# Spreading the inverse softmax sums in forgetting attention through hi/lo diagonal matrices, with the output tiles packed as two 64-partition halves

A Trainium2 kernel in raw Bass, reviewed for correctness before it was run.

## The reference

~~~python
import math
import jax, jax.numpy as jnp
from jax import lax
import numpy as np
D_MODEL = 1024
BATCH = 1
SEQ = 2048
DEPTH = 1
EPS = 1e-6
GLA_HEADS = 4
GLA_DK = 48
GLA_DV = 96
GLA_QK_WIDTH = GLA_HEADS * GLA_DK
GLA_WIDTH = GLA_HEADS * GLA_DV
GLA_RANK = 16
GLA_GATE_NORM = 16.0
GLA_CHUNK = 64
FOX_HEADS = 6
FOX_DH = 64
FOX_WIDTH = FOX_HEADS * FOX_DH
FOX_BLOCK = 128
MEM_LEN = 256
MEM_HEADS = 4
MEM_DH = 64
MEM_WIDTH = MEM_HEADS * MEM_DH
MIX_WIDTH = GLA_WIDTH + FOX_WIDTH + MEM_WIDTH
IN_SPLITS = (GLA_QK_WIDTH, GLA_QK_WIDTH, GLA_WIDTH, GLA_RANK, GLA_WIDTH,
             FOX_WIDTH, FOX_WIDTH, FOX_WIDTH, FOX_HEADS, FOX_WIDTH,
             MEM_WIDTH, MEM_WIDTH)
IN_COLS = sum(IN_SPLITS)
kernel_name = "hymba_gla_fox_memory_block"
def rmsnorm(x, g):
    xf = x.astype(jnp.float32)
    y = xf * lax.rsqrt(jnp.mean(xf * xf, axis=-1, keepdims=True) + EPS)
    return (y * g.astype(jnp.float32)).astype(x.dtype)
def gla_chunked(q, k, v, log_a):
    B, T, H, K = q.shape
    V = v.shape[-1]
    C = GLA_CHUNK
    N = T // C
    f32 = jnp.float32
    def chunks(a):
        return a.astype(f32).reshape(B, N, C, H, -1).transpose(1, 0, 3, 2, 4)
    qc = chunks(q) * (K ** -0.5)
    kc, vc, gc = chunks(k), chunks(v), chunks(log_a)
    b = jnp.cumsum(gc, axis=3)
    b_last = b[:, :, :, -1:, :]
    q_dec = qc * jnp.exp(b)
    k_dec = kc * jnp.exp(-b)
    k_to_end = kc * jnp.exp(b_last - b)
    causal = jnp.tril(jnp.ones((C, C), f32))
    attn = jnp.einsum('nbhck,nbhsk->nbhcs', q_dec, k_dec) * causal
    o_intra = jnp.einsum('nbhcs,nbhsv->nbhcv', attn, vc)
    kv_chunk = jnp.einsum('nbhsk,nbhsv->nbhkv', k_to_end, vc)
    decay_chunk = jnp.exp(b_last[:, :, :, 0, :])
    def step(S, inp):
        kv_n, dec_n = inp
        return dec_n[..., None] * S + kv_n, S
    _, S_prev = lax.scan(step, jnp.zeros((B, H, K, V), f32), (kv_chunk, decay_chunk))
    o_inter = jnp.einsum('nbhck,nbhkv->nbhcv', q_dec, S_prev)
    o = (o_intra + o_inter).transpose(1, 0, 3, 2, 4).reshape(B, T, H, V)
    return o
def fox_attention(q, k, v, log_f):
    B, T, H, D = q.shape
    nb = T // FOX_BLOCK
    scale = D ** -0.5
    c = jnp.cumsum(log_f.astype(jnp.float32), axis=1).transpose(0, 2, 1)
    kh = k.transpose(0, 2, 1, 3)
    vh = v.transpose(0, 2, 1, 3)
    q_blocks = q.transpose(0, 2, 1, 3).reshape(B, H, nb, FOX_BLOCK, D).transpose(2, 0, 1, 3, 4)
    c_blocks = c.reshape(B, H, nb, FOX_BLOCK).transpose(2, 0, 1, 3)
    starts = jnp.arange(nb, dtype=jnp.int32) * FOX_BLOCK
    key_pos = jnp.arange(T, dtype=jnp.int32)
    def one_block(args):
        qb, cb, start = args
        s = jnp.einsum('bhqd,bhkd->bhqk', qb, kh).astype(jnp.float32) * scale
        s = s + cb[..., :, None] - c[..., None, :]
        q_pos = start + jnp.arange(FOX_BLOCK, dtype=jnp.int32)
        mask = key_pos[None, :] <= q_pos[:, None]
        p = jax.nn.softmax(jnp.where(mask, s, -jnp.inf), axis=-1)
        return jnp.einsum('bhqk,bhkd->bhqd', p.astype(vh.dtype), vh)
    out = lax.map(one_block, (q_blocks, c_blocks, starts))
    return out.transpose(1, 0, 3, 2, 4).reshape(B, T, H * D)
def memory_attention(q, mk, mv):
    B, T, H, D = q.shape
    s = jnp.einsum('bthd,bmhd->bhtm', q, mk).astype(jnp.float32) * (D ** -0.5)
    p = jax.nn.softmax(s, axis=-1)
    o = jnp.einsum('bhtm,bmhd->bthd', p.astype(mv.dtype), mv)
    return o.reshape(B, T, H * D)
def hybrid_layer(x, mem, norm_g, w_in, w_alpha_up, b_alpha, b_forget, gla_norm_g,
                 mem_norm_g, w_mem_kv, w_out):
    B, T, _ = x.shape
    h = rmsnorm(x, norm_g)
    proj = h @ w_in
    idx = [int(i) for i in np.cumsum(IN_SPLITS)[:-1]]
    (g_q, g_k, g_v, g_lr, g_gate, f_q, f_k, f_v, f_fg, f_gate,
     m_q, m_gate) = jnp.split(proj, idx, axis=-1)
    z_alpha = g_lr @ w_alpha_up + b_alpha
    log_a = jax.nn.log_sigmoid(z_alpha.astype(jnp.float32)) / GLA_GATE_NORM
    o_gla = gla_chunked(g_q.reshape(B, T, GLA_HEADS, GLA_DK),
                        g_k.reshape(B, T, GLA_HEADS, GLA_DK),
                        g_v.reshape(B, T, GLA_HEADS, GLA_DV),
                        log_a.reshape(B, T, GLA_HEADS, GLA_DK))
    o_gla = rmsnorm(o_gla, gla_norm_g).reshape(B, T, GLA_WIDTH).astype(x.dtype)
    o_gla = o_gla * jax.nn.silu(g_gate)
    log_f = jax.nn.log_sigmoid((f_fg + b_forget).astype(jnp.float32))
    o_fox = fox_attention(f_q.reshape(B, T, FOX_HEADS, FOX_DH),
                          f_k.reshape(B, T, FOX_HEADS, FOX_DH),
                          f_v.reshape(B, T, FOX_HEADS, FOX_DH), log_f)
    o_fox = o_fox.astype(x.dtype) * jax.nn.silu(f_gate)
    mkv = rmsnorm(mem, mem_norm_g) @ w_mem_kv
    M = mem.shape[1]
    mk, mv = jnp.split(mkv, 2, axis=-1)
    o_mem = memory_attention(m_q.reshape(B, T, MEM_HEADS, MEM_DH),
                             mk.reshape(B, M, MEM_HEADS, MEM_DH),
                             mv.reshape(B, M, MEM_HEADS, MEM_DH))
    o_mem = o_mem.astype(x.dtype) * jax.nn.silu(m_gate)
    mixed = jnp.concatenate([o_gla, o_fox, o_mem], axis=-1)
    return x + mixed @ w_out
def setup_inputs(seed: int = 0) -> dict:
    key = jax.random.key(seed)
    ks = jax.random.split(key, 14)
    f32 = jnp.float32
    nrm = lambda k, s: jax.random.normal(k, s, f32)
    return {
        "x": nrm(ks[0], (BATCH, SEQ, D_MODEL)),
        "mem": nrm(ks[1], (BATCH, MEM_LEN, D_MODEL)),
        "norm_g": 1.0 + 0.02 * nrm(ks[2], (DEPTH, D_MODEL)),
        "w_in": nrm(ks[3], (DEPTH, D_MODEL, IN_COLS)) * D_MODEL ** -0.5,
        "w_alpha_up": nrm(ks[4], (DEPTH, GLA_RANK, GLA_QK_WIDTH)) * GLA_RANK ** -0.5,
        "b_alpha": 0.1 * nrm(ks[5], (DEPTH, GLA_QK_WIDTH)),
        "b_forget": 2.0 + 0.5 * nrm(ks[6], (DEPTH, FOX_HEADS)),
        "gla_norm_g": 1.0 + 0.02 * nrm(ks[7], (DEPTH, GLA_DV)),
        "mem_norm_g": 1.0 + 0.02 * nrm(ks[8], (DEPTH, D_MODEL)),
        "w_mem_kv": nrm(ks[9], (DEPTH, D_MODEL, 2 * MEM_WIDTH)) * D_MODEL ** -0.5,
        "w_out": nrm(ks[10], (DEPTH, MIX_WIDTH, D_MODEL)) * MIX_WIDTH ** -0.5,
        "final_norm_g": 1.0 + 0.02 * nrm(ks[11], (D_MODEL,)),
    }
def reference(x, mem, norm_g, w_in, w_alpha_up, b_alpha, b_forget, gla_norm_g,
              mem_norm_g, w_mem_kv, w_out, final_norm_g):
    h = x
    for layer in range(DEPTH):
        h = hybrid_layer(h, mem, norm_g[layer], w_in[layer], w_alpha_up[layer],
                         b_alpha[layer], b_forget[layer], gla_norm_g[layer],
                         mem_norm_g[layer], w_mem_kv[layer], w_out[layer])
    return rmsnorm(h, final_norm_g)
_drawn_inputs = setup_inputs
def setup_inputs(seed=0):
    import zlib
    import numpy as np
    out = dict(_drawn_inputs(seed))
    spreads = {}
    factors = {'norm_g': 3.728,
     'b_alpha': 3.483,
     'gla_norm_g': 8.0,
     'mem_norm_g': 8.0,
     'final_norm_g': 2.829}
    for name, (base, spread) in spreads.items():
        noise = np.random.default_rng([zlib.crc32(name.encode()), seed]).standard_normal(out[name].shape)
        drawn = base * np.exp(spread * noise) if base else spread * noise
        out[name] = __import__('jax').numpy.asarray(drawn.astype(out[name].dtype))
    for name, factor in factors.items():
        out[name] = (out[name] * factor).astype(out[name].dtype)
    return out
~~~

## The kernel before

This version passed the check below.

Parts that the change does not touch are left out, as marked.

~~~python
import concourse.bass as bass
from concourse import mybir
from contextlib import ExitStack
F32 = mybir.dt.float32
F32R = mybir.dt.float32r
BF16 = mybir.dt.bfloat16
ALU = mybir.AluOpType
ACT = mybir.ActivationFunctionType
AX = mybir.AxisListType
P = 128
D = 1024
T = 2048
M = 256
KT = D // P
TT = T // P
EPS = 1e-6
CH = 512
NCH = T // CH
GLA_H, GLA_DK, GLA_DV, GLA_R, GLA_C, GLA_GATE = 4, 48, 96, 16, 64, 16.0
FOX_H, DH = 6, 64
MEM_H = 4
MIX_T = 8
TOK_C = FOX_H * DH + FOX_H + GLA_R
FGLR = FOX_H + GLA_R
NSPLIT, NGATE, NRAW = 8, 8, 6
NCOL = NSPLIT + NGATE + NRAW
IN = [192, 192, 384, 16, 384, 384, 384, 384, 6, 384, 256, 256]
OFF = [sum(IN[:i]) for i in range(len(IN) + 1)]
G_Q, G_K, G_V, G_LR, G_GATE, F_Q, F_K, F_V, F_FG, F_GATE, M_Q, M_GATE = OFF[:-1]
HI, LO = 0, 1
PASSES = [(HI, HI), (HI, LO), (LO, HI)]
class Scratch:
    def __init__(self, nc):
        def dram(name, shape, dt):
            return nc.dram_tensor(name, shape, dt).ap()
# ... lines 36 to 45 left out
class Pools:
# ... lines 47 to 54 left out
    def sb(self, name, shape, dt=F32, side="left"):
        return self.ctx.enter_context(self.nc.sbuf_tensor(f"{self.tag}_{name}", shape, dt, side=side))
    def ps(self, name, shape, dt=F32):
        return self.ctx.enter_context(self.nc.psum_tensor(f"{self.tag}_{name}", shape, dt))
    def sem(self, name):
        if self.cleared is None:
            return self.ctx.enter_context(self.nc.semaphore(f"{self.tag}_{name}"))
        sem = self.nc.alloc_semaphore(f"{self.tag}_{name}")
        self.cleared.append(sem)
        return sem
class Constants:
    MADE = 9
# ... lines 67 to 90 left out
def memory_keys_values(nc, scr, consts, tokens, mem, mem_norm_g, w_mem_kv):
    ident = consts.ident
    MT = M // P
    KV = 2 * MEM_H * DH
    QUARTERS = 4
    QK = KT // QUARTERS
# ... lines 97 to 240 left out
class TokenStage:
    RAW = 4
# ... lines 243 to 321 left out
def project_tokens(nc, scr, tk, hT, fglr, w_cols):
    V = FOX_H * DH
# ... lines 324 to 436 left out
class ColumnUnits:
    KINDS = ["raw"] * NRAW + ["gate"] * NGATE + ["split"] * NSPLIT
    FIRST_SPLIT = NRAW + NGATE
    UNITS = NCOL * NCH
    G0 = 34
    STEPS = T // P
    M0 = 71
    TURNS = MEM_H * NCH
# ... lines 445 to 461 left out
def columns_and_linear_attention(nc, scr, ident, gla_mask, opening, tk, hT, fglr, w_cols, b_forget, w_alpha_up, b_alpha,
                                 gla_norm_g):
    CU = ColumnUnits
    R = 8
    NS = CU.STEPS
    HB = 64
    KR = HB + GLA_DK
    W2 = 2 * GLA_DV
    GV = GLA_H * GLA_DV
    RING = 4
    PAIRS = 2
    QKW = GLA_H * GLA_DK
    Z_UNITS = {10 + 2 * g: g for g in range(NCH)}
    LR_UNIT, CLEAR_UNIT = 7, 24
    gs = 1.0 / GLA_GATE
    QT, MB = CH // P, M // P
    MSCALE = DH ** -0.5
    turns = [(2 * r + e, g) for r in range(MEM_H // 2) for g in range(NCH) for e in range(2)]
    ctx = ExitStack()
    with ctx:
# ... lines 482 to 505 left out
        with gla_ctx:
# ... lines 507 to 515 left out
            S = [[kg.sb(f"S{r}{p}", [KR, W2]) for p in range(PAIRS)] for r in range(RING)]
# ... lines 517 to 550 left out
        KV_DMAS = 16 * (4 + 5)
# ... lines 552 to 556 left out
        IN_DMAS = 16 * 5
        CLEARS = 4 + 1 + RING * PAIRS
        raw = scr.raw.rearrange("(j p) t -> j p t", p=P)
        with nc.Block() as block:
# ... lines 561 to 987 left out
            def _(dve):
# ... lines 989 to 1031 left out
                def mask(n):
# ... lines 1033 to 1035 left out
                    nc.vector.tensor_tensor(am[:, :], aps[:, :], gla_mask[:, :, :].rearrange("p h t -> p (h t)"),
                                            ALU.mult).then_inc(masked, 1)
                def normalise(n):
                    dve.wait_ge(squared, GLA_H * (n + 1))
                    nc.vector.tensor_scalar(ms[:, :], ss[:, :], 1.0 / GLA_DV, EPS, ALU.mult, ALU.add).then_inc(ms_done, 1)
                    dve.wait_ge(rstd_done, n + 1)
                    nc.vector.tensor_tensor(on[:, :].rearrange("p (h d) -> p h d", d=GLA_DV),
# ... lines 1043 to 1045 left out
                def advance_states(n):
# ... lines 1047 to 1050 left out
                    for e in range(2):
                        m = 2 * n + e
                        for p in range(PAIRS):
                            if m:
                                dve.wait_ge(state_done, 2 * PAIRS * (m - 1) + 2 * p + 2)
                            for h in range(2):
                                rows = slice(HB * h, HB * h + GLA_DK)
                                cols = slice(h * GLA_DV, (h + 1) * GLA_DV)
                                nc.vector.scalar_tensor_tensor(
                                    S[(m + 1) % RING][p][rows, cols], S[m % RING][p][rows, cols],
                                    dec[n % 2][rows, p, e:e + 1],
                                    kvps[e][rows, p * W2 + h * GLA_DV:p * W2 + (h + 1) * GLA_DV],
                                    ALU.mult, ALU.add).then_inc(state_done, 1)
                def gated(n):
                    dve.wait_ge(oT_done, n + 1)
                    dve.wait_ge(gate_ready, 3 * (n + 1))
                    if n >= 2:
                        dve.wait_ge(mix_stored[n % 2], 16 * (n // 2))
                    nc.vector.tensor_tensor(mx[n % 2][:, :, :], ots[:, 0:3 * P].rearrange("p (j t) -> p j t", t=P),
                                            gate[n % 2][:, :, :], ALU.mult).then_inc(mixed, 1)
                def evacuate(u):
                    j, c = divmod(u, NCH)
                    s = u % 2
                    if CU.KINDS[j] == "split":
# ... lines 1075 to 1077 left out
                        nc.vector.tensor_tensor(stage[s][LO][:, :].bitcast(F32R), cps[s][:, :], stage[s][HI][:, :],
                                                ALU.subtract).then_inc(evacuated, 1)
                    elif CU.KINDS[j] == "raw":
                        dve.wait_ge(projected, u + 1)
                        if u >= 2:
                            dve.wait_ge(stored[s], CU.sent_before(u))
                        nc.vector.tensor_copy(stage[s][HI][:, :], cps[s][:, :]).then_inc(evacuated, 1)
                def memory_add(t):
# ... lines 1086 to 1103 left out
                def memory_invert(t):
                    dve.wait_ge(m_expd, QT * (t + 1))
                    if t >= 2:
                        dve.wait_ge(m_normed, QT * (t - 1))
                    nc.vector.reciprocal(rinv[t % 2][:, :], rsum[t % 2][:, :]).then_inc(m_inverted, 1)
                def forget_sums():
                    dve.wait_ge(act_rows, 3)
                    nc.vector.scalar_tensor_tensor(f, f, 0.0, a, ALU.min, ALU.subtract).then_inc(dve_rows, 1)
                    dve.wait_ge(dve_rows, 2)
                    nc.vector.memset(a, -3e38).then_inc(dve_rows, 1)
                    dve.wait_ge(dve_rows, 3)
                    nc.vector.tensor_tensor_scan(f, f, a, 0.0, ALU.add, ALU.max).then_inc(dve_rows, 1)
                dve.wait_ge(rows_copied, 1)
                dve.wait_ge(bias_loaded, 16)
                nc.vector.tensor_scalar(f, f, bf[:, 0:1], None, ALU.add).then_inc(dve_rows, 1)
                for u in range(CU.UNITS):
                    if u == 2:
# ... lines 1121 to 1152 left out
            def _(pool):
                def split(j):
# ... lines 1155 to 1161 left out
                    nc.gpsimd.tensor_tensor(w[s][LO][:, :, :], w_raw[s][:, :, :], w[s][HI][:, :, :].bitcast(F32),
                                            ALU.subtract).then_inc(w_lo, 1)
                def forget_rows():
                    pool.wait_ge(rows_copied, 1)
                    pool.dma_start(scr.lr, rT[FOX_H:FGLR, :]).then_inc(rows_stored, 16)
                    pool.wait_ge(dve_rows, 4)
                    nc.gpsimd.tensor_scalar(f, f, float(R), 1.0, ALU.mult, ALU.mult).then_inc(pool_rows, 1)
                    pool.wait_ge(pool_rows, 1)
                    nc.gpsimd.tensor_copy(parts[HI][:, :], f).then_inc(pool_rows, 1)
                    pool.wait_ge(pool_rows, 2)
                    nc.gpsimd.tensor_tensor(parts[LO][:, :], f, parts[HI][:, :].bitcast(F32), ALU.subtract
                                            ).then_inc(pool_rows, 1)
                    pool.wait_ge(pool_rows, 3)
                    for i in (HI, LO):
                        pool.dma_start(scr.crow[i], parts[i][:, :].bitcast(F32)).then_inc(rows_stored, 16)
                    pool.wait_ge(rows_stored, 48)
                    for i in (HI, LO):
                        nc.gpsimd.tensor_scalar(parts[i][:, :], parts[i][:, :].bitcast(F32), -1.0, 1.0,
                                                ALU.mult, ALU.mult).then_inc(pool_rows, 1)
                    pool.wait_ge(pool_rows, 5)
                    for i in (HI, LO):
                        pool.dma_start(scr.crow[2 + i], parts[i][:, :].bitcast(F32)).then_inc(rows_stored, 16)
                    pool.wait_ge(rows_stored, 80)
                def reset_marks():
# ... lines 1186 to 1198 left out
                def rstds(n):
                    pool.wait_ge(ms_done, n + 1)
                    if n:
                        pool.wait_ge(on_done, n)
                    nc.gpsimd.tensor_tensor(rstd[:, :], ms[:, :], minus_half[:, :], ALU.pow).then_inc(rstd_done, 1)
                def gates(n):
                    if n == 0:
                        pool.wait_ge(gn_loaded, 16 * 6)
                    pool.wait_ge(gate_loaded[n % 2], 16 * (n // 2 + 1))
                    for j in range(3):
                        nc.gpsimd.tensor_scalar(gate[n % 2][:, j, :], gate[n % 2][:, j, :], gn[:, j:j + 1], 1.0,
                                                ALU.mult, ALU.mult).then_inc(gate_ready, 1)
                def decayed_keys(n):
                    pool.wait_ge(em_done, n + 1)
                    if n:
                        pool.wait_ge(attn_done, n)
                        pool.wait_ge(kT_done, n)
                    nc.gpsimd.tensor_tensor(kd[:, :, :], kk_[n % 2][:, :, :], em[:, :, :], ALU.mult).then_inc(k_decayed, 1)
                    pool.wait_ge(ee_done, n + 1)
                    nc.gpsimd.tensor_tensor(kte[:, :, :], kk_[n % 2][:, :, :], ee[:, :, :], ALU.mult).then_inc(k_decayed, 1)
                    pool.wait_ge(ep_done, n + 1)
                    if n >= 2:
# ... lines 1221 to 1225 left out
                def fill_opening():
                    pool.wait_ge(w_lo, NCOL)
                    pool.wait_ge(m_normed, QT * (CU.turn_at(CU.UNITS - 7, -2) + 1))
                    qb, kb = opening.part("qb"), opening.part("kb")
                    pool.memset(kb[half(1), :].bitcast(F32), 0.0).then_inc(opening.zeroed, 1)
# ... lines 1231 to 1241 left out
                def memory_norm(t):
                    pool.wait_ge(m_inverted, t + 1)
                    for i in range(QT):
                        nc.gpsimd.tensor_scalar(prob[t % 2][:, i, :], prob[t % 2][:, i, :], rinv[t % 2][:, i:i + 1], 1.0,
                                                ALU.mult, ALU.mult).then_inc(m_normed, 1)
                def memory_output(n):
                    pool.wait_ge(m_gate_loaded, 16 * (n + 1))
                    pool.wait_ge(m_added, 2 * (n + 1))
                    if n:
                        pool.wait_ge(m_stored, 16 * n)
                    nc.gpsimd.tensor_tensor(om[:, :], o[:, :], mgate[:, :], ALU.mult).then_inc(m_gated, 1)
                split(0)
                pool.dma_start(bf[:, :], b_forget.rearrange("a h -> h a")).then_inc(bias_loaded, 16)
# ... lines 1255 to 1287 left out
class Ring:
    def __init__(self, it, per):
        self.it, self.per = it, per
    def at(self, n):
        return self.it * self.per + n
class Opening:
    TILES = ("qa", "qb", "ka", "kb", "v")
    LOADS = 9
# ... lines 1296 to 1306 left out
class Head:
# ... lines 1308 to 1327 left out
    def fill(self, eng, c0, n):
# ... lines 1329 to 1333 left out
        eng.memset(kb[DH:DH + 4, :].bitcast(F32), 1.0).then_inc(filled, 1)
    def send(self, eng, piece, dst, src):
        eng.dma_start(dst.bitcast(F32), src).then_inc(self.loaded[piece], 16)
    def source(self, tile, part, c0, n):
        rows = slice(DH * self.e, DH * (self.e + 1))
# ... lines 1339 to 1364 left out
def forgetting_attention(nc, scr, ident, ident_b, mask, opening, first, weights_out):
    NG = T // CH
    ROUNDS = FOX_H // 2
    SCALE = DH ** -0.5
    QT = CH // P
    PT = 4
    DEPTH = PT - 1
# ... lines 1372 to 1379 left out
    keys_of = lambda g: CH * (g + 1)
    ctx = ExitStack()
    with ctx:
        k = Pools(nc, ctx, "fox")
        second = Head(nc, ctx, scr, 1)
        heads = (first, second)
        prob = [k.sb(f"prob{b}", [P, QT, T]) for b in range(2)]
        pT = [[k.sb(f"pT{b}{i}", [P, CH], F32R) for i in (HI, LO)] for b in range(PT)]
        nmax = [k.sb(f"nmax{b}", [P, CH // P, 4]) for b in range(2)]
        nm = [k.sb(f"nm{b}", [P, CH // P]) for b in range(2)]
        rsum = [k.sb(f"rsum{b}", [P, CH // P]) for b in range(2)]
        rinv = [k.sb(f"rinv{b}", [P, CH // P]) for b in range(2)]
        gate = [k.sb(f"gate{b}", [DH, CH]) for b in range(2)]
        low = k.sb("low", [DH, CH])
        scale = [k.sb(f"scale{b}", [DH, CH]) for b in range(2)]
        o = [k.sb(f"o{b}", [DH, CH]) for b in range(2)]
        om = [k.sb(f"om{b}", [DH, CH]) for b in range(2)]
        sps = [k.ps(f"sps{b}", [P, CH]) for b in range(2)]
        tps = [k.ps(f"tps{b}", [P, CH]) for b in range(3)]
        ops = [k.ps(f"ops{b}", [P, CH]) for b in range(2)]
        rps = k.ps("rps", [P, CH])
        names = ("pool_goes gate_scaled gate_loaded0 gate_loaded1 scored negated maxed expd transposed pt_hi pt_lo "
                 "weighed inverted spread low_done added scaled gated sp_goes").split()
        (pool_goes, gate_scaled, gate_loaded0, gate_loaded1, scored, negated, maxed, expd, transposed, pt_hi, pt_lo,
         weighed, inverted, spread, low_done, added, scaled, gated, sp_goes) = map(k.sem, names)
        gate_loaded, stored = (gate_loaded0, gate_loaded1), weights_out.heads_stored
        n_scores = sum(len(list(score_units(*t))) for t in turns)
        n_keys = sum(len(list(key_units(*t))) for t in turns)
        n_turns = len(turns)
        def at_turn(t):
            return (sum(len(list(score_units(*x))) for x in turns[:t]),
                    sum(len(list(key_units(*x))) for x in turns[:t]))
        def plan(t, last):
            units = list(key_units(*turns[t]))
            ahead = [] if last and t + 1 == n_turns else list(score_units(*turns[(t + 1) % n_turns]))
            done, tiles, out = 0, 0, []
            for m in range(len(units)):
# ... lines 1417 to 1420 left out
            return ahead, out
        def ends(t, m):
            return t >= 1 and m == 3
        def rounds(eng, round_):
            with eng.Fori(0, ROUNDS - 1) as r:
                round_(r, False)
            round_(ROUNDS - 1, True)
        with nc.Block() as block:
            @block.sync
            def _(sp):
                def load_gate(r, t):
                    e, g = turns[t]
                    src = scr.gates[bass.ds(r + 3, 1), DH * e:DH * (e + 1), g * CH:(g + 1) * CH]
                    sp.dma_start(gate[t % 2][:, :], src.rearrange("a p t -> (a p) t")).then_inc(gate_loaded[t % 2], 16)
                for s in range(2):
                    sp.wait_ge(opening.stored[s], ColumnUnits.sent_before(NCH * (ColumnUnits.FIRST_SPLIT + 6) + s))
                first.load_queries(sp, 0, 1, 1)
                first.load_keys(sp, 0, 1, 1)
                first.load_values(sp, 0, 1, 1)
                load_gate(0, 0)
                for g in range(2, NCH):
                    first.load_queries(sp, 0, g, g)
                    first.load_keys(sp, 0, g, g)
                    first.load_high(sp, 0, g, g)
                    sp.wait_ge(first.filled, 2 * g)
                    first.load_sums(sp, 0, g, g)
# ... lines 1447 to 1452 left out
                for s in range(2):
                    sp.wait_ge(opening.stored[s], ColumnUnits.sent_before(ColumnUnits.UNITS + s))
                sp.wait_ge(opening.memory_stored, 8 * ColumnUnits.TURNS)
                def round_(r, last):
                    for t, (e, g) in enumerate(turns):
                        if last and t == NG + 2:
                            for b in range(2):
                                sp.wait_ge(stored[b], 16 * (r * (n_turns // 2) + (NG + 2 - b) // 2))
                            weights_out.load_mix(sp, 0)
                            weights_out.load_mix(sp, 1)
                            for kk in range(weights_out.OWN, MIX_T):
                                weights_out.load(sp, kk)
                        sp.wait_ge(gated, r * n_turns + t + 1)
                        sp.sem_inc(sp_goes, 1)
                        dst = scr.mix[4 * g:4 * g + 4, DH * e:DH * (e + 1), bass.ds(r + 3, 1), :]
                        sp.dma_start(dst.rearrange("a p b t -> p a (b t)"),
                                     om[t % 2][:, :].rearrange("p (a t) -> p a t", t=P)).then_inc(stored[t % 2], 16)
                        if t + 2 < n_turns:
                            load_gate(r, t + 2)
                        elif not last:
                            load_gate(r + 1, t + 2 - n_turns)
                        if not last and t + 2 in (n_turns // 2, n_turns):
                            sp.wait_ge(scored, r * n_scores + at_turn(t + 2)[0])
                            sp.sem_inc(sp_goes, 1)
                            if e == 0:
                                for g in range(NCH):
                                    first.load_qk(sp, r + 1, g, g)
                            else:
                                second.load_qk(sp, r + 1, 0, 0, NCH)
# ... lines 1482 to 1489 left out
            def _(pe):
                def round_(r, last, prologue=False):
                    S, K, G, E = Ring(r, n_scores), Ring(r, n_keys), Ring(r, n_turns), Ring(r, QT * n_turns)
                    def scores(u, n):
# ... lines 1494 to 1498 left out
                        if n >= 2:
                            pe.wait_ge(negated, S.at(n - 1))
                        wide = max(w, 2 * P)
                        qa, qb = (heads[e].cols(x, g)[:, i * P:(i + 1) * P] for x in ("qa", "qb"))
# ... lines 1503 to 1510 left out
                    def transposes(u, n, t, q0):
                        e, g, j, i0 = u
                        pe.wait_ge(pt_lo, K.at(n - 2 if n >= 3 else 0))
                        for i in range(i0, QT):
                            if q0:
                                pe.wait_ge(expd, E.at(QT * t + i + 1))
                            mm = nc.tensor.transpose(tps[n % 3][:, i * P:(i + 1) * P],
                                                     prob[t % 2][:, i, j * P:(j + 1) * P], ident[:, :])
                        mm.then_inc(transposed, 1)
                    def weigh(u, n, t, first, last):
                        e, g, j, i0 = u
                        if first:
                            pe.wait_ge(added, G.at(max(t - 1, 0)))
                        for i in (HI, LO):
                            if i == HI:
                                pe.wait_ge(pt_hi, K.at(n + 1))
                            else:
                                pe.wait_ge(pt_lo, K.at(n + 1))
                            mm = nc.tensor.matmul(ops[t % 2][:, i0 * P:CH], heads[e].value(j), pT[n % PT][i][:, i0 * P:CH],
                                                  start=(first and i == HI), stop=(last and i == LO),
                                                  skip_group_check=True)
                        mm.then_inc(weighed, 1)
                    def spread_sums(t):
                        pe.wait_ge(inverted, G.at(t + 1))
                        pe.wait_ge(scaled, G.at(t))
                        for i in range(4):
                            mm = nc.tensor.matmul(rps[0:DH, i * P:(i + 1) * P],
                                                  rinv[t % 2][:, i:i + 1].to_broadcast([P, DH]), ident[:, :],
                                                  start=True, stop=True)
                        mm.then_inc(spread, 1)
                    if prologue:
                        for n, u in enumerate(score_units(*turns[0])):
                            scores(u, n)
                        return
                    waiting = []
                    for t in range(n_turns):
                        k0, s1 = at_turn(t)[1], at_turn(t + 1)[0]
                        ahead, steps = plan(t, last)
                        for m, (u, made, _) in enumerate(steps):
                            transposes(u, k0 + m, t, m == 0)
                            for a in made:
# ... lines 1552 to 1563 left out
            def _(act):
                def round_(r, last, prologue=False):
                    K, G, E = Ring(r, n_keys), Ring(r, n_turns), Ring(r, QT * n_turns)
                    def exponentials(t, i):
                        w = keys_of(turns[t % n_turns][1]) - (CH - P * (i + 1))
                        act.wait_ge(maxed, E.at(QT * t + i + 1))
                        nc.scalar.activation(prob[t % 2][:, i, 0:w], prob[t % 2][:, i, 0:w], ACT.Exp,
                                             bias=nm[t % 2][:, i:i + 1], scale=-1.0,
                                             accum_out=rsum[t % 2][:, i:i + 1]).then_inc(expd, 1)
                    def pt_high(u, n):
                        e, g, j, i0 = u
                        act.wait_ge(transposed, K.at(n + 1))
                        act.wait_ge(weighed, K.at(max(n - PT + 1, 0)))
                        nc.scalar.activation(pT[n % PT][HI][:, i0 * P:CH], tps[n % 3][:, i0 * P:CH], ACT.Copy
                                             ).then_inc(pt_hi, 1)
                    def low_half(t):
                        act.wait_ge(weighed, K.at(at_turn(t + 1)[1]))
                        act.wait_ge(added, G.at(t))
                        nc.scalar.activation(low[:, :], ops[t % 2][DH:P, :], ACT.Copy).then_inc(low_done, 1)
                        act.wait_ge(spread, G.at(t + 1))
                        act.wait_ge(gated, G.at(max(t - 1, 0)))
                        nc.scalar.activation(scale[t % 2][:, :], rps[0:DH, :], ACT.Copy).then_inc(scaled, 1)
                    if prologue:
                        for i in range(QT):
                            exponentials(0, i)
                        return
                    for t in range(n_turns):
                        k0 = at_turn(t)[1]
                        for m, (u, _, tiles) in enumerate(plan(t, last)[1]):
                            pt_high(u, k0 + m)
                            for i in tiles:
                                exponentials(t + 1, i)
                            if ends(t, m):
                                low_half(t - 1)
# ... lines 1598 to 1602 left out
                for s in range(2):
                    act.wait_ge(opening.stored[s], ColumnUnits.sent_before(ColumnUnits.UNITS + s))
                act.wait_ge(opening.memory_stored, 8 * ColumnUnits.TURNS)
                rounds(act, round_)
            @block.vector
            def _(dve):
                def round_(r, last, prologue=False):
                    S, K, G, E = Ring(r, n_scores), Ring(r, n_keys), Ring(r, n_turns), Ring(r, QT * n_turns)
                    def negate(u, n, t):
                        e, g, i, c, w = u
                        dve.wait_ge(scored, S.at(n + 1))
                        if t >= 1 and i == 0 and c == 0:
                            dve.wait_ge(transposed, K.at(at_turn(t - 1)[1]))
                        nc.vector.tensor_scalar(prob[t % 2][:, i, c * CH:c * CH + w], sps[n % 2][:, 0:w], -SCALE, None,
                                                ALU.mult, ALU.min, accum_out=nmax[t % 2][:, i, c:c + 1]
                                                ).then_inc(negated, 1)
                        if c == g:
                            dve.wait_ge(negated, S.at(n + 1))
                            nc.vector.tensor_reduce(nm[t % 2][:, i:i + 1], nmax[t % 2][:, i, 0:c + 1], AX.X, ALU.min
                                                    ).then_inc(maxed, 1)
                    def pt_low(u, n):
                        e, g, j, i0 = u
                        dve.wait_ge(pt_hi, K.at(n + 1))
                        nc.vector.tensor_tensor(pT[n % PT][LO][:, i0 * P:CH], tps[n % 3][:, i0 * P:CH],
                                                pT[n % PT][HI][:, i0 * P:CH].bitcast(F32), ALU.subtract
                                                ).then_inc(pt_lo, 1)
                    def invert(t):
                        dve.wait_ge(expd, E.at(QT * (t + 1)))
                        dve.wait_ge(spread, G.at(max(t - 1, 0)))
                        nc.vector.reciprocal(rinv[t % 2][:, :], rsum[t % 2][:, :]).then_inc(inverted, 1)
                    def add(t):
                        dve.wait_ge(low_done, G.at(t + 1))
                        dve.wait_ge(gated, G.at(max(t - 1, 0)))
                        nc.vector.tensor_tensor(o[t % 2][:, :], ops[t % 2][0:DH, :], low[:, :], ALU.add
                                                ).then_inc(added, 1)
                    if prologue:
                        for n, u in enumerate(score_units(*turns[0])):
                            negate(u, n, 0)
                        return
                    for t in range(n_turns):
                        k0, s1 = at_turn(t)[1], at_turn(t + 1)[0]
                        ahead, steps = plan(t, last)
                        invert(t)
                        for m, (u, made, _) in enumerate(steps):
                            for a in made:
                                negate(ahead[a], s1 + a, t + 1)
                            pt_low(u, k0 + m)
                            if ends(t, m):
                                add(t - 1)
                    add(n_turns - 1)
                round_(0, False, prologue=True)
                rounds(dve, round_)
            @block.gpsimd
            def _(pool):
                for g in range(1, NCH):
                    first.fill(pool, g, 1)
                second.fill(pool, 0, NCH)
                pool.wait_ge(first.filled, 2 * (NCH - 1))
                pool.wait_ge(second.filled, 2)
                def round_(r, last):
                    G = Ring(r, n_turns)
                    def gated_output(t):
                        b = t % 2
                        pool.wait_ge(gate_loaded[b], 16 * (r * (n_turns // 2) + t // 2 + 1))
                        pool.wait_ge(scaled, G.at(t + 1))
                        nc.gpsimd.tensor_tensor(gate[b][:, :], scale[b][:, :], gate[b][:, :], ALU.mult
                                                ).then_inc(gate_scaled, 1)
                        pool.wait_ge(gate_scaled, G.at(t + 1))
                        pool.wait_ge(added, G.at(t + 1))
                        pool.wait_ge(stored[b], 16 * (r * (n_turns // 2) + t // 2))
                        pool.sem_inc(pool_goes, 1)
                        nc.gpsimd.tensor_tensor(om[b][:, :], o[b][:, :], gate[b][:, :], ALU.mult).then_inc(gated, 1)
                    for t in range(n_turns):
                        for m, (u, _, _) in enumerate(plan(t, last)[1]):
                            if ends(t, m):
                                gated_output(t - 1)
                    gated_output(n_turns - 1)
                rounds(pool, round_)
    return 8 * ROUNDS * n_turns
class OutWeights:
    OWN = 3
    ORDER = [4 * g + a for g in reversed(range(NCH)) for a in range(TT // NCH)]
    def __init__(self, nc, ctx, scr, w_out, final_norm_g):
        self.nc, self.scr, self.w_out, self.final_norm_g = nc, scr, w_out, final_norm_g
        k = Pools(nc, ctx, "outw")
        self.g = k.sb("g", [P, D])
        self.raw = [k.sb(f"raw{s}", [P, D]) for s in range(self.OWN)]
        self.mix_raw = [k.sb(f"mix{s}", [P, MIX_T, P]) for s in range(2)]
# ... lines 1691 to 1705 left out
def project_out(nc, out, x, weights, head_stores):
    x_t = x[0].rearrange("(t p) d -> t p d", p=P)
    out_t = out[0].rearrange("(t p) d -> t p d", p=P)
    NC = D // CH
    ORDER, w_raw, mix_raw, g = weights.ORDER, weights.raw, weights.mix_raw, weights.g
    LAST = TT - 1
    ctx = ExitStack()
    with ctx:
# ... lines 1714 to 1725 left out
        x_loaded, stored = (x_loaded0, x_loaded1), (stored0, stored1)
        def parts(n):
            return [slice(CH * c, CH * (c + 1)) for c in range(NC)] if n == LAST else [slice(0, D)]
        with nc.Block() as block:
            @block.sync
            def _(sp):
# ... lines 1732 to 1737 left out
                for n in range(2, TT):
                    sp.wait_ge(mix_lo, n - 1)
                    weights.load_mix(sp, n)
                    sp.wait_ge(added, n - 1)
                    load_x(n)
            @block.tensor
            def _(pe):
                for t in range(TT):
                    if t >= 2:
                        pe.wait_ge(added, t - 1)
                    if t:
                        pe.wait_ge(mix_lo, t + 1)
# ... lines 1750 to 1763 left out
            def _(dve):
                def mix_low(n):
                    s = n % 2
                    dve.wait_ge(mix_hi, n + 1)
                    nc.vector.tensor_tensor(mix[s][LO][:, :, :], mix_raw[s][:, :, :], mix[s][HI][:, :, :].bitcast(F32),
                                            ALU.subtract).then_inc(mix_lo, 1)
                for kk in range(MIX_T):
                    dve.wait_ge(w_hi, kk + 1)
                    nc.vector.tensor_tensor(w[LO][:, kk, :], w_raw[kk][:, :], w[HI][:, kk, :].bitcast(F32),
                                            ALU.subtract).then_inc(w_lo, 1)
                    if kk in (0, MIX_T - 1):
                        mix_low(min(kk, 1))
                dve.wait_ge(weights.g_loaded, 16)
                for n in range(TT):
                    s = n % 2
                    dve.wait_ge(x_loaded[s], 16 * (n // 2 + 1))
                    for i, cols in enumerate(parts(n)):
                        dve.wait_ge(projected, n + i + 1)
                        nc.vector.tensor_tensor(y[s][:, cols], yps[s][:, :, :].rearrange("p c n -> p (c n)")[:, cols],
                                                xin[s][:, cols], ALU.add).then_inc(added, 1)
                    dve.wait_ge(squared, n + len(parts(n)))
                    if n == LAST:
                        nc.vector.tensor_tensor(st[:, 0:1], st[:, 0:1], st[:, 4:5], ALU.add).then_inc(summed, 1)
                        dve.wait_ge(summed, 1)
                    nc.vector.tensor_scalar(st[:, 1:2], st[:, 0:1], 1.0 / D, EPS, ALU.mult, ALU.add
                                            ).then_inc(mean_done, 1)
                    dve.wait_ge(rstd_done, n + 1)
                    if n >= 2:
                        dve.wait_ge(stored[s], 16 * (n // 2))
                    for cols in parts(n):
                        nc.vector.scalar_tensor_tensor(o[s][:, cols], y[s][:, cols], st[:, 3:4], g[:, cols], ALU.mult,
                                                       ALU.mult).then_inc(normed, 1)
                    if n + 2 < TT:
                        mix_low(n + 2)
            @block.gpsimd
            def _(pool):
# ... lines 1800 to 1810 left out
                for n in range(TT):
                    pool.wait_ge(mean_done, n + 1)
                    nc.gpsimd.tensor_tensor(st[:, 3:4], st[:, 1:2], st[:, 2:3], ALU.pow).then_inc(rstd_done, 1)
                    if n + 2 < TT:
                        mix_high(n + 2)
            @block.scalar
            def _(act):
                for kk in range(MIX_T):
                    act.wait_ge(w_loaded[kk], 16)
                    nc.scalar.activation(w[HI][:, kk, :], w_raw[kk][:, :], ACT.Copy).then_inc(w_hi, 1)
                for n in range(TT):
                    s = n % 2
                    for i, cols in enumerate(parts(n)):
                        act.wait_ge(added, n + i + 1)
                        nc.scalar.activation(junk[:, cols], y[s][:, cols], ACT.Square, accum_out=st[:, 4 * i:4 * i + 1]
                                             ).then_inc(squared, 1)
                    for i, cols in enumerate(parts(n)):
                        act.wait_ge(normed, n + i + 1)
                        act.dma_start(out_t[ORDER[n]][:, cols], o[s][:, cols]).then_inc(stored[s], 16)
                act.wait_ge(stored[0], 16 * (TT // 2))
                act.wait_ge(stored[1], 16 * (TT // 2 + 1))
def hymba_block(nc, out, x, mem, norm_g, w_cols, w_tok, w_alpha_up, b_alpha, b_forget, gla_norm_g, mem_norm_g,
                w_mem_kv, w_out, final_norm_g):
# ... lines 1834 to 1856 left out
_OUTS = [((1, T, D), "float32")]
# ... lines 1858 to 1870 left out
def kernel(**inputs):
# ... lines 1872 to 1876 left out
    for name, a in laid_out(inputs).items():
        arrays[f"in_{name}"] = a
        args[name] = nc.dram_tensor(f"in_{name}", a.shape, mybir.dt.from_np(a.dtype), kind="ExternalInput").ap()
    shape, dtype = _OUTS[0]
    out = nc.dram_tensor("out_0", shape, mybir.dt.from_np(np.dtype(dtype)), kind="ExternalOutput").ap()
# ... lines 1882 to 1885 left out
~~~

## The change

The four fp32 matmuls that spread `rinv` along the free axis become two F32R matmuls of N = 512. GpSimd splits `rinv` into high and low F32R parts and multiplies each by the identity to make `diag`. TensorE then multiplies an all-ones stationary operand by the two diagonals into `rps`. To make room, `gate`, `low`, `scale`, `o` and `om` become one 128-partition tile each, with even turns in partitions 0–63 and odd turns in 64–127.

~~~diff
--- before.py
+++ after.py
@@ -1388,21 +1388,23 @@
         nmax = [k.sb(f"nmax{b}", [P, CH // P, 4]) for b in range(2)]
         nm = [k.sb(f"nm{b}", [P, CH // P]) for b in range(2)]
         rsum = [k.sb(f"rsum{b}", [P, CH // P]) for b in range(2)]
         rinv = [k.sb(f"rinv{b}", [P, CH // P]) for b in range(2)]
-        gate = [k.sb(f"gate{b}", [DH, CH]) for b in range(2)]
-        low = k.sb("low", [DH, CH])
-        scale = [k.sb(f"scale{b}", [DH, CH]) for b in range(2)]
-        o = [k.sb(f"o{b}", [DH, CH]) for b in range(2)]
-        om = [k.sb(f"om{b}", [DH, CH]) for b in range(2)]
+        ones = k.sb("ones", [P, P], F32R)
+        rparts = [[k.sb(f"rpart{b}{i}", [P, CH // P], F32R) for i in (HI, LO)] for b in range(2)]
+        diag = [[k.sb(f"diag{b}{i}", [P, CH // P, P], F32R) for i in (HI, LO)] for b in range(2)]
+        gate_t, low_t, scale_t, o_t, om_t = (k.sb(n, [P, CH]) for n in "gate low scale o om".split())
+        gate, low, scale, o, om = ([x[DH * b:DH * (b + 1), :] for b in range(2)]
+                                   for x in (gate_t, low_t, scale_t, o_t, om_t))
         sps = [k.ps(f"sps{b}", [P, CH]) for b in range(2)]
         tps = [k.ps(f"tps{b}", [P, CH]) for b in range(3)]
         ops = [k.ps(f"ops{b}", [P, CH]) for b in range(2)]
         rps = k.ps("rps", [P, CH])
         names = ("pool_goes gate_scaled gate_loaded0 gate_loaded1 scored negated maxed expd transposed pt_hi pt_lo "
-                 "weighed inverted spread low_done added scaled gated sp_goes").split()
+                 "weighed inverted ones_made rinv_hi rinv_lo diag_done spread low_done added scaled gated sp_goes").split()
         (pool_goes, gate_scaled, gate_loaded0, gate_loaded1, scored, negated, maxed, expd, transposed, pt_hi, pt_lo,
-         weighed, inverted, spread, low_done, added, scaled, gated, sp_goes) = map(k.sem, names)
+         weighed, inverted, ones_made, rinv_hi, rinv_lo, diag_done, spread, low_done, added, scaled, gated,
+         sp_goes) = map(k.sem, names)
         gate_loaded, stored = (gate_loaded0, gate_loaded1), weights_out.heads_stored
         n_scores = sum(len(list(score_units(*t))) for t in turns)
         n_keys = sum(len(list(key_units(*t))) for t in turns)
         n_turns = len(turns)
@@ -1430,9 +1432,9 @@
             def _(sp):
                 def load_gate(r, t):
                     e, g = turns[t]
                     src = scr.gates[bass.ds(r + 3, 1), DH * e:DH * (e + 1), g * CH:(g + 1) * CH]
-                    sp.dma_start(gate[t % 2][:, :], src.rearrange("a p t -> (a p) t")).then_inc(gate_loaded[t % 2], 16)
+                    sp.dma_start(gate[t % 2], src.rearrange("a p t -> (a p) t")).then_inc(gate_loaded[t % 2], 16)
                 for s in range(2):
                     sp.wait_ge(opening.stored[s], ColumnUnits.sent_before(NCH * (ColumnUnits.FIRST_SPLIT + 6) + s))
                 first.load_queries(sp, 0, 1, 1)
                 first.load_keys(sp, 0, 1, 1)
@@ -1465,9 +1467,9 @@
                         sp.wait_ge(gated, r * n_turns + t + 1)
                         sp.sem_inc(sp_goes, 1)
                         dst = scr.mix[4 * g:4 * g + 4, DH * e:DH * (e + 1), bass.ds(r + 3, 1), :]
                         sp.dma_start(dst.rearrange("a p b t -> p a (b t)"),
-                                     om[t % 2][:, :].rearrange("p (a t) -> p a t", t=P)).then_inc(stored[t % 2], 16)
+                                     om[t % 2].rearrange("p (a t) -> p a t", t=P)).then_inc(stored[t % 2], 16)
                         if t + 2 < n_turns:
                             load_gate(r, t + 2)
                         elif not last:
                             load_gate(r + 1, t + 2 - n_turns)
@@ -1530,14 +1532,13 @@
                                                   start=(first and i == HI), stop=(last and i == LO),
                                                   skip_group_check=True)
                         mm.then_inc(weighed, 1)
                     def spread_sums(t):
-                        pe.wait_ge(inverted, G.at(t + 1))
+                        pe.wait_ge(diag_done, G.at(t + 1))
                         pe.wait_ge(scaled, G.at(t))
-                        for i in range(4):
-                            mm = nc.tensor.matmul(rps[0:DH, i * P:(i + 1) * P],
-                                                  rinv[t % 2][:, i:i + 1].to_broadcast([P, DH]), ident[:, :],
-                                                  start=True, stop=True)
+                        for i in (HI, LO):
+                            mm = nc.tensor.matmul(rps[:, :], ones[:, :], diag[t % 2][i][:, :, :].rearrange("p i q -> p (i q)"),
+                                                  start=(i == HI), stop=(i == LO))
                         mm.then_inc(spread, 1)
                     if prologue:
                         for n, u in enumerate(score_units(*turns[0])):
                             scores(u, n)
@@ -1578,12 +1579,13 @@
                                              ).then_inc(pt_hi, 1)
                     def low_half(t):
                         act.wait_ge(weighed, K.at(at_turn(t + 1)[1]))
                         act.wait_ge(added, G.at(t))
-                        nc.scalar.activation(low[:, :], ops[t % 2][DH:P, :], ACT.Copy).then_inc(low_done, 1)
+                        nc.scalar.activation(low[t % 2], ops[t % 2][DH * (1 - t % 2):DH * (2 - t % 2), :], ACT.Copy
+                                             ).then_inc(low_done, 1)
                         act.wait_ge(spread, G.at(t + 1))
                         act.wait_ge(gated, G.at(max(t - 1, 0)))
-                        nc.scalar.activation(scale[t % 2][:, :], rps[0:DH, :], ACT.Copy).then_inc(scaled, 1)
+                        nc.scalar.activation(scale[t % 2], rps[DH * (t % 2):DH * (t % 2 + 1), :], ACT.Copy).then_inc(scaled, 1)
                     if prologue:
                         for i in range(QT):
                             exponentials(0, i)
                         return
@@ -1627,14 +1629,14 @@
                                                 pT[n % PT][HI][:, i0 * P:CH].bitcast(F32), ALU.subtract
                                                 ).then_inc(pt_lo, 1)
                     def invert(t):
                         dve.wait_ge(expd, E.at(QT * (t + 1)))
-                        dve.wait_ge(spread, G.at(max(t - 1, 0)))
+                        dve.wait_ge(rinv_lo, G.at(max(t - 1, 0)))
                         nc.vector.reciprocal(rinv[t % 2][:, :], rsum[t % 2][:, :]).then_inc(inverted, 1)
                     def add(t):
                         dve.wait_ge(low_done, G.at(t + 1))
                         dve.wait_ge(gated, G.at(max(t - 1, 0)))
-                        nc.vector.tensor_tensor(o[t % 2][:, :], ops[t % 2][0:DH, :], low[:, :], ALU.add
+                        nc.vector.tensor_tensor(o[t % 2], ops[t % 2][DH * (t % 2):DH * (t % 2 + 1), :], low[t % 2], ALU.add
                                                 ).then_inc(added, 1)
                     if prologue:
                         for n, u in enumerate(score_units(*turns[0])):
                             negate(u, n, 0)
@@ -1658,25 +1660,45 @@
                     first.fill(pool, g, 1)
                 second.fill(pool, 0, NCH)
                 pool.wait_ge(first.filled, 2 * (NCH - 1))
                 pool.wait_ge(second.filled, 2)
+                pool.memset(ones[:, :].bitcast(F32), 1.0).then_inc(ones_made, 1)
+                pool.wait_ge(ones_made, 1)
                 def round_(r, last):
                     G = Ring(r, n_turns)
+                    def diagonals(t):
+                        parts, sums = rparts[t % 2], rinv[t % 2]
+                        pool.wait_ge(inverted, G.at(t + 1))
+                        pool.wait_ge(spread, G.at(max(t - 1, 0)))
+                        pool.wait_ge(gated, G.at(t))
+                        pool.sem_inc(pool_goes, 1)
+                        nc.gpsimd.tensor_copy(parts[HI][:, :], sums[:, :]).then_inc(rinv_hi, 1)
+                        pool.wait_ge(rinv_hi, G.at(t + 1))
+                        pool.sem_inc(pool_goes, 1)
+                        nc.gpsimd.tensor_tensor(parts[LO][:, :], sums[:, :], parts[HI][:, :].bitcast(F32), ALU.subtract
+                                                ).then_inc(rinv_lo, 1)
+                        pool.wait_ge(rinv_lo, G.at(t + 1))
+                        pool.sem_inc(pool_goes, 1)
+                        for i in (HI, LO):
+                            mm = nc.gpsimd.tensor_tensor(
+                                diag[t % 2][i][:, :, :], ident[:, :].unsqueeze(1).to_broadcast([P, QT, P]),
+                                parts[i][:, :].bitcast(F32).unsqueeze(2).to_broadcast([P, QT, P]), ALU.mult)
+                        mm.then_inc(diag_done, 1)
                     def gated_output(t):
                         b = t % 2
                         pool.wait_ge(gate_loaded[b], 16 * (r * (n_turns // 2) + t // 2 + 1))
                         pool.wait_ge(scaled, G.at(t + 1))
-                        nc.gpsimd.tensor_tensor(gate[b][:, :], scale[b][:, :], gate[b][:, :], ALU.mult
+                        nc.gpsimd.tensor_tensor(gate[b], scale[b], gate[b], ALU.mult
                                                 ).then_inc(gate_scaled, 1)
                         pool.wait_ge(gate_scaled, G.at(t + 1))
                         pool.wait_ge(added, G.at(t + 1))
                         pool.wait_ge(stored[b], 16 * (r * (n_turns // 2) + t // 2))
                         pool.sem_inc(pool_goes, 1)
-                        nc.gpsimd.tensor_tensor(om[b][:, :], o[b][:, :], gate[b][:, :], ALU.mult).then_inc(gated, 1)
+                        nc.gpsimd.tensor_tensor(om[b], o[b], gate[b], ALU.mult).then_inc(gated, 1)
                     for t in range(n_turns):
-                        for m, (u, _, _) in enumerate(plan(t, last)[1]):
-                            if ends(t, m):
-                                gated_output(t - 1)
+                        if t:
+                            gated_output(t - 1)
+                        diagonals(t)
                     gated_output(n_turns - 1)
                 rounds(pool, round_)
     return 8 * ROUNDS * n_turns
 class OutWeights:
~~~

## The check

The check is the build for the chip, then a run in the instruction-level simulator with its race detector on. The run must end, and the outputs must be finite and agree with the reference within bounds. The ways it can end:

A. it passes
B. a data race: two accesses to the same memory (SBUF, PSUM or DRAM) that nothing orders, a PSUM bank conflict among them
C. a semaphore race: a wait that different increments can meet, or an increment or clear that is not ordered with a wait and can change what the wait sees
D. deadlock or hang: instructions wait on each other for ever, whether the build finds the cycle, the simulator stops, or the run times out
E. NaN or inf turns up in an output or on the way
F. wrong values: finite, but they differ from the reference by more than the check allows
G. a read of memory that was never written or still holds another tile's data, or an access out of bounds
H. the build refuses the kernel: no space, an operand or instruction that the hardware rules do not allow, or a check of the builder such as low-precision accumulation
I. the chip stops the program with an error

## The review, before the run

**Algebra.** `rps[m, i*P+q]` is the sum over p of ones × ident[p,q] × part[p,i], which is `rinv[q,i]` on all 128 rows. This equals the old result, now also available at partition 64. HI starts the group and LO stops it. N is 512 fp32, one bank. `parts[HI]` and `parts[LO]` are already rounded to F32R, and multiplying by 0 or 1 adds no error. Numerics are safe.

**Halves.** For odd t, `low` takes ops rows 0:64 into partitions 64:128, and `add` uses ops rows 64:128. For even t it is the old arrangement. The sum of the two value halves is symmetric, so both are right. The operands of `add` and of both gating products start on the same partition. ScalarE already moved data between partitions 64 and 0. No unwritten half is read.

**Semaphore list.** The 23 names and the 23 unpacked variables are in the same order. The new semaphores each have a single incrementing engine, Pool.

**rinv.** DVE writes it and Pool reads it after `inverted >= G.at(t+1)`. It is rewritten after `rinv_lo >= G.at(max(t-1,0))`, so turn t-2 has been read. At t = 0 and 1 of a later round the threshold 8r covers turns 6 and 7. Safe.

**rparts.** The copy is followed by `wait_ge(rinv_hi, ...)`, the subtract by `wait_ge(rinv_lo, ...)`, and then the products run. They are rewritten two turns later, after `spread >= G.at(max(t-1,0))`, which follows `diag_done` of turn t-2. Safe.

**diag.** PE waits `diag_done >= G.at(t+1)`, and Pool rewrites after spread(t-2). Only the LO product carries the increment. The HI write is therefore ordered only by Pool retiring instructions in order. The GpSimd queue is FIFO per core and an instruction completes when all cores finish, so this should hold. It does depart from the visible code, which gives every non-PE instruction its own increment.

**ones.** The memset is waited on by Pool itself before any `diag_done`, so PE sees it.

**rps, ops, o, scale.** The `scaled`, `added`, `low_done` and `gated` waits are unchanged. PSUM use stays at 2+3+2+1 = 8 banks.

**Deadlock.** spread(t) now needs diagonals(t), which follows gated_output(t-1). That needs scaled(t-1) and added(t-1), which ACT and DVE issue at turn t, m = 3. The old `scaled >= G.at(t)` wait already forced PE to place spread(t) after that step. At the end of a round, diagonals(7) needs gated_output(6), which is reachable from turn 7's own steps. invert(0) of the next round needs rinv_lo of turn 7, also reachable. There is no cycle.

**Build.** Memsets through `.bitcast(F32)` into an F32R tile, and Pool writes of F32R, have precedents in the code. SBUF per partition: the old tiles take 9 × 2048 = 18432 bytes. The new ones take 5 × 2048 + 512 + 64 + 4 × 2048 = 19008, which is 576 more. `prob` (64 KiB), `pT` (16 KiB), two heads and the output weights make this tight, but probably it fits.

**Least trusted place.** This is the reuse of SBUF across stages. Column-stage stores may still be in flight when this block starts. ACT waits for `opening.stored` and `opening.memory_stored` before its rounds. Pool does not wait for them, and SP issues `load_gate(0, 0)` after only a partial wait.

Pool now writes `ones`, `rparts[0]` and `diag[0]` before ACT's guard takes effect. The early gate load also lands about 8.6 KiB higher than before. If a column-stage `stage` tile or the memory `om` tile lies under those bytes, it is a write against an unfinished DMA read. `ones` and most of `diag[0]` fall where `gate0` and `gate1` used to be, and `gate0` was already written early without trouble. The shifted `gate_t` cannot be closed from the visible lines, because the placement code is left out.

Chances: A 0.51, B 0.32, C 0.02, D 0.03, E 0.01, F 0.02, G 0.01, H 0.07, I 0.01.

Forecast: A

## The result

The version passed the check.

## An earlier try

An earlier version of this change failed with a data race:

~~~text
RaceCondition: Serialization hazard (Pool instruction with Q7 core 0 reading SBUF partitions 64-79 then Pool instruction with Q7 core 4 reading SBUF partitions 64-79): the earlier instruction is Pool instruction #356 and engine Pool is only synchronized with Pool instructions through #355 when the current instruction issues; two Q7 cores both reading, or both writing, the same 16 SBUF partitions at the same time can corrupt data and hang the Pool engine (seen on trn2 hardware). Make the Pool engine wait for the earlier instruction's completion before it issues the current one.
Earlier instruction:
I-12429 :  PL TensorTensor out=[dt.float32@fox_om_set+32768:[[512, 64], [1, 512]]] in=[dt.float32@fox_o_set+32768:[[512, 64], [1, 512]], dt.float32@fox_gate_set+32768:[[512, 64], [1, 512]]] op=AluOpType.mult  update:S[fox_gated]++1
Current instruction:
I-12435 :  PL TensorCopy out=[dt.float32r@fox_rpart00_set:[[4, 128], [1, 4]]] in=[dt.float32@fox_rinv0_set:[[4, 128], [1, 4]]]  update:S[fox_rinv_hi]++1
~~~

From that version to this one:

~~~diff
--- before.py
+++ after.py
@@ -1663,18 +1663,19 @@
                 pool.wait_ge(second.filled, 2)
                 pool.memset(ones[:, :].bitcast(F32), 1.0).then_inc(ones_made, 1)
                 pool.wait_ge(ones_made, 1)
                 def round_(r, last):
                     G = Ring(r, n_turns)
                     def diagonals(t):
                         parts, sums = rparts[t % 2], rinv[t % 2]
                         pool.wait_ge(inverted, G.at(t + 1))
                         pool.wait_ge(spread, G.at(max(t - 1, 0)))
+                        pool.wait_ge(gated, G.at(t))
                         pool.sem_inc(pool_goes, 1)
                         nc.gpsimd.tensor_copy(parts[HI][:, :], sums[:, :]).then_inc(rinv_hi, 1)
                         pool.wait_ge(rinv_hi, G.at(t + 1))
                         pool.sem_inc(pool_goes, 1)
                         nc.gpsimd.tensor_tensor(parts[LO][:, :], sums[:, :], parts[HI][:, :].bitcast(F32), ALU.subtract
                                                 ).then_inc(rinv_lo, 1)
                         pool.wait_ge(rinv_lo, G.at(t + 1))
                         pool.sem_inc(pool_goes, 1)
                         for i in (HI, LO):
~~~

## Which parts matter

Each of these was run through the same check:

- the change without its part at lines 1469 to 1539 (from `om[t % 2][:, :].rearrange("p (a t) -> p a t", t=P)).then_inc(stored[t `) of the kernel before: read memory that it had not written, or went out of bounds ("RuntimeError: Attempt to read data for psum tensor fox_rps (id: 32) accessed memory that's potentially conflicting with /   - cg_mops1 (line 58, ")

## Why

**Pool after Pool, across the packed halves.** This is the riskiest place, and the earlier try decides it. `gated_output` of an odd turn works on `om[1]`, `o[1]` and `gate[1]`, which now start at partition 64. The tool message shows that Q7 core 0 then serves partitions 64–79. `diagonals` copies `rinv` on all 128 partitions, where core 4 serves 64–79.

Two different cores would thus read the same 16 partitions with nothing ordering them. Without a wait the check stopped with that hazard. It was reported between a product into the upper half of `om` and the copy into `rpart00`, so between an odd turn's output and the diagonals of an even turn. Which trip it was is not settled.

The line added since is `pool.wait_ge(gated, G.at(t))`. `Ring.at` gives `r * n_turns + t`, so the wait covers `gated_output(t - 1)`. At t = 0 of a later round it covers the last turn of the round before. It cannot block for ever on its own account, because in Pool's code order `gated_output(t - 1)` stands before `diagonals(t)`.

**The opposite direction.** After `diagonals(t)` the next Pool work is `gated_output(t)`, which for odd t again uses the upper half with shifted cores. Before its first product it waits `pool.wait_ge(scaled, G.at(t + 1))`. `scaled` follows `spread`, and `spread` follows `pe.wait_ge(diag_done, G.at(t + 1))`, so the diagonals are finished. The even half starts at partition 0, where cores and partitions match the full-height operations.

At start-up, `fill` writes `kb` from row 64. Both `filled` waits stand before the memset of `ones`.

**`rps` on all rows.** `scale` for odd turns reads `rps[DH:P]`. The new matmul writes `rps[:, :]` because its stationary operand is a full `ones`. The run without lines 1469 to 1539 restores the old `rps[0:DH, ...]` output. It failed reading `fox_rps` where the bytes may still belong to `cg_mops1`, which fits the unwritten upper half.

**Reuse of `rinv`, `rparts` and `diag`.** DVE rewrites `rinv` after `dve.wait_ge(rinv_lo, G.at(max(t - 1, 0)))`. The subtract that raises `rinv_lo` is issued after the copy has finished, so both readers of turn t-2 are done. Pool rewrites `rparts` and `diag` after `spread` of turn t-2. Only the LO product raises `diag_done`. HI runs just before it on the same partitions and the same cores, and the check accepted this.

**PSUM.** `rps` is rewritten after `pe.wait_ge(scaled, G.at(t))`. In `ops`, ACT reads one half and raises `low_done`, and only then does DVE read the other. The two readers of one bank therefore do not overlap.

**Values.** Each column of `diag` has at most one nonzero element, so the ones-matmul returns HI plus LO of `rinv[q, i]`. Swapping the halves of `ops` by turn leaves their sum unchanged. The outputs agreed within the bounds.

**Not settled.** The SBUF placement under the shifted tiles is in lines left out. The passing run shows only that no collision was found. The place of `spread_sums` in PE's order is also left out; the run ended, so no cycle arose. Dropping one of the other waits alone was not run.

## On a chip

The tool message says that two Q7 cores reading the same 16 partitions at once can corrupt data and hang the Pool engine on trn2, and here the `gated` wait prevents that between an odd turn's output and the next diagonals. The HI diagonal has no increment of its own, so on a chip it relies on each core working in order. The Trainium skill's "GPSIMD Engine Reference" says that completion requires all eight cores and that consecutive Pool instructions are no barrier between cores; no chip run is shown.

## The review in hindsight

The forecast was right. The step that carried most weight was the algebra together with the halves: `rps` holds the inverse sums "on all 128 rows" and "No unwritten half is read". The run with the old spread restored confirms that the full-height matmul is what makes this true.

There is a real gap. The review says "The `scaled`, `added`, `low_done` and `gated` waits are unchanged", which holds for the guards of `rps`, `ops`, `o` and `scale` that it lists there. It does not name `pool.wait_ge(gated, G.at(t))`, which the diff adds in `diagonals`, and the earlier try shows that this line is what keeps the version from the reported race.

The review noted that the GpSimd queue is FIFO per core. It used this only for the HI diagonal and never compared operands starting at partition 64 with 128-partition operands on the same engine. Its share for a data race rested mainly on SBUF placement instead, which the passing run did not bear out.

## What to carry to other kernels

When GpSimd operands move to a different start partition, list each pair of Pool instructions, consecutive or not, with no wait for the earlier one's completion between them, and ask which core serves each group of 16 partitions. When a reader moves to another half of a PSUM tile, check that the producer writes that half too.
